# A change to a kernel

A Trainium2 kernel in raw Bass. Each change is traced through the code before it is run; then its result is given, and at the end why.

## The inputs

From the reference program:

~~~python
D_MODEL = 1024
BATCH = 1
SEQ = 512
DEPTH = 1
D_MIX = D_MODEL
ATTN_HEAD_DIM = 64
ATTN_HEADS = (D_MIX // 2) // ATTN_HEAD_DIM
ATTN_KV_HEADS = 2
ATTN_WIDTH = ATTN_HEADS * ATTN_HEAD_DIM
ATTN_KV_WIDTH = ATTN_KV_HEADS * ATTN_HEAD_DIM
WINDOW = 128
BLOCK = 128
ROPE_THETA = 10000.0
GLA_HEADS = 4
GLA_WIDTH = D_MIX - ATTN_WIDTH
GLA_DV = GLA_WIDTH // GLA_HEADS
GLA_DK = GLA_DV // 2
GLA_QK_WIDTH = GLA_HEADS * GLA_DK
GLA_GATE_RANK = 16
GLA_GATE_TAU = 16.0
GLA_CHUNK = 64
D_FF = 2816
PLE_DIM = 256
EPS = 1e-6
IN_SIZES = (ATTN_WIDTH, ATTN_KV_WIDTH, ATTN_KV_WIDTH,
            GLA_QK_WIDTH, GLA_QK_WIDTH, GLA_WIDTH, GLA_GATE_RANK, GLA_WIDTH)
D_IN = sum(IN_SIZES)
DEPTH_2 = 2
MEM_LEN = 256
BLOCK_Q = 128
CONV_W = 3
CONV_CH = D_MODEL // 2
DIFF_HEADS = 4
DIFF_HEAD_DIM = 64
DIFF_V_DIM = 2 * DIFF_HEAD_DIM
DIFF_QK = DIFF_HEADS * 2 * DIFF_HEAD_DIM
DIFF_WIDTH = DIFF_HEADS * DIFF_V_DIM
EVEN_IN = 3 * CONV_CH + 2 * DIFF_QK + DIFF_WIDTH
SB_HEADS = 16
def setup_inputs(seed=0):
    out = dict(first_inputs(seed))
    for name, value in second_inputs(seed + 1).items():
        if name != "x":
            out[name + "_2"] = value
    return out
def setup_inputs(seed=0):
    import zlib
    import numpy as np
    out = dict(_drawn_inputs(seed))
    spreads = {}
    factors = {'q_norm': 8.0,
     'k_norm': 7.386,
     'attn_sinks': 8.0,
     'ple_gate_norm': 4.704,
     'norm_xattn_2': 8.0,
     'norm_mem_2': 8.0,
     'norm_ffn_2': 3.997,
     'even_q_gain_2': 7.149,
     'even_k_gain_2': 7.4,
     'even_subln_2': 6.174,
     'x_q_gain_2': 8.0,
     'x_k_gain_2': 8.0}
    for name, (base, spread) in spreads.items():
        noise = np.random.default_rng([zlib.crc32(name.encode()), seed]).standard_normal(out[name].shape)
        drawn = base * np.exp(spread * noise) if base else spread * noise
        out[name] = __import__('jax').numpy.asarray(drawn.astype(out[name].dtype))
    for name, factor in factors.items():
        out[name] = (out[name] * factor).astype(out[name].dtype)
    return out
~~~

## The kernel

This version passes the check below. Parts that the changes do not touch are left out, as marked.

~~~python
from contextlib import ExitStack
import concourse.bass as bass
import numpy as np
from concourse import mybir
P = 128
SEQ = 512
D = 1024
KT = D // P
DFF = 2816
FT = DFF // P
EPS = 1e-6
NEG = -1e30
TILES = 16
SLAB = TILES * P
NB = SEQ // P
MEM = 256
# ... lines 17 to 20 left out
AX = mybir.AxisListType.X
GROUPS = [8, 8, 6]
DOWN = KT // 2
MLP_SLABS = sum(GROUPS) + DOWN * len(GROUPS)
MIX1_SLABS = 10
MIX1_FIRST = 6
EVEN_SLABS = 12
EVEN_FIRST = 6
ODD_SLABS = 12
CROSS_SLABS = 12
# ... lines 31 to 34 left out
AT_PLE = AT_MLP2 + MLP_SLABS + 1
AT_EVEN = AT_PLE + DOWN
AT_CROSS0 = AT_EVEN + EVEN_SLABS + DOWN
AT_CONV0 = AT_CROSS0 + CROSS_SLABS + DOWN
AT_ODD = AT_CONV0 + MLP_SLABS
AT_CROSS1 = AT_ODD + ODD_SLABS + DOWN
AT_CONV1 = AT_CROSS1 + CROSS_SLABS + DOWN
SLABS = AT_CONV1 + MLP_SLABS
PIECES = 4
TRI = 10 * P
FAR = 3 * P
UNITS = [(3, 2), (1,), (0,)]
UNIT_COLUMNS = [FAR, 3 * P, 4 * P]
UNIT_AT = [0, FAR, FAR + 3 * P]
M1C = 2 * SEQ + 2 * P
RANK = 16
# ... lines 51 to 53 left out
DIFF_ITEMS = [(h, b) for h in range(4) for b in range(NB)]
CROSS_ITEMS = [(h, half) for h in range(4) for half in range(2)]
SQUARES_MIX1 = 4 + 1 + 4
SQUARES_EVEN = 4 + 4 + 4
SQUARES_CROSS = KT + KT
SQUARES_BEFORE_CROSS = [SQUARES_MIX1 + SQUARES_EVEN, SQUARES_MIX1 + SQUARES_EVEN + SQUARES_CROSS]
# ... lines 60 to 68 left out
    at, ends, i = {}, {}, 0
# ... lines 70 to 83 left out
    at, out = 0, {}
# ... lines 85 to 97 left out
    def done(self, sem):
        k = sem.name
        self.n[k] = self.n.get(k, 0) + 1
        self.eng.wait_ge(sem, self.i * self.per.get(k, 0) + self.n[k])
# ... lines 102 to 109 left out
def build(nc, wstream, gains, conv_w, lam_in, base, rope, later, gla_masks, alibi, gate_up,
          x_in, p_in, mem_in, out):
    ctx = ExitStack()
    with ctx:
        def sb(name, shape, dt=FP32, scope=ctx):
            return scope.enter_context(nc.sbuf_tensor(name, shape, dt))
        def sem(name):
            return ctx.enter_context(nc.semaphore(name))
# ... lines 118 to 126 left out
        with ExitStack() as s:
            h_hi = sb("h_hi", [P, 8, SEQ], FP32R, s)
# ... lines 129 to 134 stand in the diff
                mix_hi = sb("mix_hi", [P, 2, SEQ], FP32R, t)
                mix_lo = sb("mix_lo", [P, 2, SEQ], FP32R, t)
# ... lines 137 to 141 left out
        with ExitStack() as s:
            ev_y = sb("ev_y", [P, 4, SEQ], FP32, s)
            ev_q = sb("ev_q", [P, 4, SEQ], FP32, s)
            ev_k = sb("ev_k", [P, 4, SEQ], FP32, s)
            ev_v = sb("ev_v", [P, NB, SEQ], FP32, s)
        with ExitStack() as s:
# ... lines 148 to 150 left out
            with ExitStack() as t:
                query_hi = sb("query_hi", [P, 2, SEQ], FP32R, t)
                query_lo = sb("query_lo", [P, 2, SEQ], FP32R, t)
# ... lines 154 to 162 left out
        ident = sb("ident", [P, P])[:]
        g_sb = sb("g_sb", [P, GAINS])
        stat = sb("stat", [P, 40])
# ... lines 166 to 169 left out
        sq = sb("sq", [P, 2, SEQ])
# ... lines 171 to 174 left out
        rs_x = sb("rs_x", [P, SEQ])
# ... lines 176 to 179 left out
        sums = sb("sums", [P, SEQ])
        with ExitStack() as s:
            sums_hi = sb("sums_hi", [P, SEQ], FP32R, s)
        tmp = sb("tmp", [P, SEQ])
        ident_r = sb("ident_r", [P, P], FP32R)
        sums_r = sb("sums_r", [P, 2, P], FP32R)
        ones_r, halves_r = sums_r[:, 0, :], sums_r[:, 1, :]
        ones, halves = ones_r.bitcast(FP32), halves_r.bitcast(FP32)
# ... lines 188 to 199 left out
            pl_lo = sb("pl_lo", [P, 2, SEQ], FP32R, s)
        with ExitStack() as s:
# ... lines 202 to 215 stand in the diff
                gl_state = sb("gl_state", [P, NB - 1, 2, P], FP32, t)
                gl_a = sb("gl_a", [P, 2, 8, P], FP32, t)
# ... lines 218 to 230 stand in the diff
            cr_mhi = sb("cr_mhi", [P, KT, MEM], FP32R, s)
            cr_mlo = sb("cr_mlo", [P, KT, MEM], FP32R, s)
            cr_v = sb("cr_v", [P, 2, D], FP32, s)
        with ExitStack() as s:
            od_v = sb("od_v", [P, NB, D], FP32, s)
            od_mask = sb("od_mask", [P, 3, P], FP32, s)
            od_later = sb("od_later", [P, 3, P], FP32R, s)
            od_a = sb("od_a", [P, 2, TRI], FP32, s)
        ps = ctx.enter_context(nc.psum_tensor("ps", [P, 8, SEQ], FP32))
# ... lines 240 to 248 left out
        acc_free = sem("acc_free")
# ... lines 250 to 266 left out
        sq_ready = sem("sq_ready")
        sq_added = sem("sq_added")
        sq_cut = sem("sq_cut")
# ... lines 270 to 272 left out
        v_step = sem("v_step")
# ... lines 274 to 278 left out
        pt_ready = sem("pt_ready")
        pt_copied = sem("pt_copied")
        pv_ready = sem("pv_ready")
        ident_ready = sem("ident_ready")
        band_ready = sem("band_ready")
        slide_copied = sem("slide_copied")
        rot_ready = [sem(f"rot_ready{t}") for t in range(5)]
# ... lines 286 to 292 stand in the diff
        silu_ready = sem("silu_ready")
# ... lines 294 to 327 left out
        aux = {k: sem("landed_" + k) for k in
               ["m1_c", "gup", "gl_mask", "p", "bias", "lam", "mem0", "mem1", "taps0", "taps1", "od_mask"]}
        out_written = sem("out_written")
        SS = 4
        JOB_BANKS = [4, 7]
# ... lines 333 to 342 left out
        def acc(c, j):
            return ps[:, pair_of(c) + j, :]
        def acc_rows(c):
            b = pair_of(c)
            return ps[:, b:b + 2, :].rearrange("p b (r n) -> p (b r) n", r=2)
# ... lines 348 to 361 left out
        def even_parts(i):
# ... lines 363 to 368 stand in the diff
            return ps[:, 4 + 2 * bp:6 + 2 * bp, :].rearrange("p c (a n) -> p (c a) n", n=P)
# ... lines 370 to 381 left out
        def query_bank(job):
            return 6 + job % 2
        def unit_bank(u):
            return [4, 6, pair_of(AT_ODD + ODD_SLABS - 2)][u]
# ... lines 386 to 389 left out
        def unit_parts(t, u):
            at, w = UNIT_AT[u], UNIT_COLUMNS[u]
            if u == 0 and t % 2 == 0:
                tiles = (od_s_even, od_hi_even, od_lo_even)
            else:
                tiles = (od_s, od_hi, od_lo)
            return [tile[:, :, at:at + w] for tile in tiles]
        def head_sums():
            return ps[:, 4:6, 256:512]
        def spread(ap, n):
            return ap.unsqueeze(1).to_broadcast([ap.shape[0], n, ap.shape[1]])
        block = ctx.enter_context(nc.Block())
        @block.sync
        def _(sp):
# ... lines 404 to 445 left out
        def _(pe):
# ... lines 447 to 489 left out
            def sum_squares(tiles, mat=ones, cols=SEQ, bank=None):
                if n["job"] >= 2:
                    pe.wait_ge(rs_ready, n["job"] - 1)
                bank = JOB_BANKS[n["job"] % 2] if bank is None else bank
                for k in range(tiles):
                    pe.wait_ge(sq_ready, n["sq"] + 1)
                    mm_(ps[:, bank, 0:cols], mat, sq[:, n["sq"] % 2, 0:cols],
# ... lines 497 to 509 stand in the diff
            def sum_rows(cols=SEQ, in_parts=True):
# ... lines 511 to 513 left out
                if n["job"]:
                    pe.wait_ge(rs_ready, n["job"])
# ... lines 516 to 631 left out
            def attention(slabs, items, score_parts, p_blocks, outputs, turn_banks, between, scored=None, late=()):
                i0, N, T = n["it"], len(items), len(turn_banks)
                pe.wait_ge(rs_used, n["job"])
                for i in range(N + 3):
                    if i < N:
# ... lines 637 to 640 left out
                        parts = score_parts(i, *items[i])
# ... lines 642 to 657 left out
                    if i >= 3:
                        pe.wait_ge(pt_copied, i0 + i - 2)
# ... lines 660 to 671 left out
            for t in range(2):
                sum_cut(halves_r, mix_parts(t), JOB_BANKS[n["job"] % 2])
            to_positions(c + 3, P + RANK)
            sum_cut(halves_r, mix_parts(0), JOB_BANKS[n["job"] % 2])
# ... lines 676 to 688 stand in the diff
            n["op"] += KT
            def slide_scores(i, t, b):
                lo = max(b - 1, 0) * P
                w = (b + 1) * P - lo
# ... lines 693 to 829 left out
                         ev_k[64 * j:64 * j + 64, h, 0:w], ev_bias[:, h, SEQ - w:SEQ]) for j in range(2)]
# ... lines 831 to 842 stand in the diff
                for j in range(2):
                    o, w = acc(c, j), slice((j * KT + k) * P, (j * KT + k + 1) * P)
                    mm_(o, w_hi[:, c % 4, w], op_hi[:, k, :], start=first, stop=False)
                    mm_(o, w_hi[:, c % 4, w], op_lo[:, k, :], start=False, stop=False)
                    mm = mm_(o, w_lo[:, c % 4, w], op_hi[:, k, :], start=False, stop=last)
                if last:
                    mm.then_inc(slab_done, 1)
            def head_sum(h):
                pe.wait_ge(sq_ready, n["sq"] + 1)
# ... lines 852 to 895 left out
            def cross(at, layer):
# ... lines 897 to 899 left out
                def project_keys(h):
# ... lines 901 to 906 left out
                    for k in range(KT):
                        if h == 0:
                            pe.wait_ge(mem_ready, KT * layer + k + 1)
                        for j in range(2):
# ... lines 911 to 915 left out
                            mm = mm_(o, w_lo[:, c % 4, w], cr_mhi[:, k, :], start=False, stop=(k == KT - 1),
                                     skip_group_check=True)
# ... lines 918 to 949 left out
                job0 = n["job"]
# ... lines 951 to 957 stand in the diff
                n["op"] += KT
# ... lines 959 to 1024 left out
            for d in range(8):
                to_features(AT_ODD + d, wait=(op_ready, n["op"]) if d == 0 else None)
# ... lines 1027 to 1030 left out
            def stick_scores(t, u):
                if t:
                    pe.wait_ge(a_made, 3 * (t - 1) + u + 1)
                for kb in UNITS[u]:
                    b, at = unit_bank(u), block_at(kb)[1]
                    for j in range(2):
# ... lines 1037 to 1057 stand in the diff
                if t >= 2:
                    pe.wait_ge(o_read, t - 1)
                for kb in reversed(range(NB)):
                    (of, at), w = block_at(kb), SEQ - kb * P
                    pe.wait_ge(a_made, 3 * t + of + 1)
# ... lines 1063 to 1073 left out
            pe.wait_ge(acc_free, AT_ODD + ODD_SLABS + 1)
# ... lines 1075 to 1092 left out
        def _(act):
            done = Signals(act).done
            n = {"sq": 0, "job": 0, "tile": 0, "it": 0, "h": 0, "conv": 0, "summed": 0, "xsq": 0, "norm": 0,
                 "used": 0}
# ... lines 1097 to 1142 left out
            def norm_x(name, at, early):
                def high_part(k):
                    f_(op_hi[:, k, :], x[:, k, :], ACT.Copy, scale=gcol(name, k)).then_inc(op_hi_ready, 1)
                def updated(k):
                    if at:
                        act.wait_ge(acc_free, at - DOWN + k // 2 + 3)
                    else:
                        act.wait_ge(x_landed[k // 2], 16)
                for k in range(KT - 4):
                    updated(k)
                    if early:
                        high_part(k)
                    square_sum(x[:, k, :])
                if at:
                    high(at + 2)
                for k in range(KT - 2):
                    if not early:
                        n["used"] += 1
                        act.wait_ge(op_used, n["used"])
                    if k >= KT - 4:
                        updated(k)
                    if k >= KT - 4 or not early:
                        high_part(k)
                    if k >= KT - 4:
                        square_sum(x[:, k, :])
                if not early:
                    n["used"] += 1
                for k in range(KT - 2, KT):
                    updated(k)
                    high_part(k)
                for k in range(KT - 2, KT):
                    square_sum(x[:, k, :])
# ... lines 1175 to 1245 left out
            def exponentials(it, s, width, sinks=None, ring=3):
                act.wait_ge(m_ready, it + 1)
                st = 10 * (it % 3)
                for j in range(2):
                    o = s[:, it % ring, j, 0:width]
                    ins = f_(o, scores_of(it, j, width), ACT.Exp, bias=stat[:, st + 2 + j:st + 3 + j], scale=0.125,
                             accum_out=stat[:, st + 4 + j:st + 5 + j])
                    if sinks is not None:
                        ins = f_(stat[:, st + 6 + j:st + 7 + j], gcol("sinks", sinks + j), ACT.Exp,
                                 bias=stat[:, st + 2 + j:st + 3 + j])
                ins.then_inc(e_ready, 1)
            def copy_turned(it, pt, width, banks):
                act.wait_ge(pt_ready, it + 1)
                if it - n["it"] >= 2:
# ... lines 1260 to 1265 stand in the diff
                    if i in ahead:
                        ahead[i]()
# ... lines 1268 to 1312 left out
            for t in range(2):
# ... lines 1314 to 1324 stand in the diff
            f_(sp, m1_la[:].rearrange("p a n -> p (a n)"), ACT.Abs).then_inc(a_step, 1)
            done(a_step)
            f_(sp, sp, ACT.Exp, scale=-1.0).then_inc(a_step, 1)
# ... lines 1328 to 1337 left out
            def to_end(t):
                if t == 0:
                    act.wait_ge(gl_e_ready, 1)
                for b in range(NB):
                    at = slice(b * P, (b + 1) * P)
                    ins = f_(m1_la[:, t, at], m1_b[:, t, at], ACT.Exp, scale=-1.0,
# ... lines 1344 to 1433 left out
            for h in range(4):
                ins = f_(ev_bias[:, h, :], ev_s[:, h // 2, h % 2, :], ACT.Copy)
            ins.then_inc(bias_ready, 1)
# ... lines 1437 to 1444 left out
            f_(stat[:, 32:34], stat[:, 32:34], ACT.Exp).then_inc(lam_exps, 1)
# ... lines 1446 to 1448 left out
            def last_rms():
                inverse_rms(P, bank=4)
            def memory_and_weights():
                load_memory(0)
# ... lines 1453 to 1459 stand in the diff
                       15: lambda: square_made(ev_q[:, 2, :])})
            square_made(ev_q[:, 3, :])
            inverse_rms(P, bank=5)
            memory_high(0)
            high(AT_EVEN + EVEN_SLABS + 3)
# ... lines 1465 to 1467 left out
            def cross(at, layer):
                def square_keys(h):
                    for k in range(2):
                        square_made(cr_k[:, 2 * h + k, :], at + KEY_SLABS[h])
                def inverse_rms_query():
                    inverse_rms(2 * P, SEQ, 2, query_bank(n["job"]))
                norm_x(f"x{layer}", at, False)
                high(at + 3)
                inverse_rms_x()
                square_keys(0)
                high(at + 4)
                high(at + 5)
                for h in range(4):
                    if h == 0:
                        inverse_rms(2 * P, MEM, 2, query_bank(n["job"]))
                    else:
                        inverse_rms_query()
                    for k in range(2):
                        square_made(cr_q[:, 2 * h + k, :], at + QUERY_SLABS[h])
                    high(at + QUERY_SLABS[h] + 4)
                i0, N = n["it"], len(CROSS_ITEMS)
                for i in range(N + 1):
                    if i < N:
                        it = i0 + i
                        act.wait_ge(m_ready, it + 1)
                        st = 10 * (it % 3)
                        for j in range(2):
                            ins = f_(cr_s[:, it % 2, j, :], ps[:, 4 + i % 2, j * MEM:(j + 1) * MEM], ACT.Exp,
                                     bias=stat[:, st + 2 + j:st + 3 + j], scale=(2 * P) ** -0.5,
                                     accum_out=stat[:, st + 4 + j:st + 5 + j])
                        ins.then_inc(e_ready, 1)
                        if i == 0:
                            inverse_rms_query()
                        if i in CROSS_SUMS:
                            inverse_rms(2 * P, MEM, 2, 2 - keys_bank(at) if CROSS_SUMS[i][1] else keys_bank(at))
                    if i - 1 in CROSS_ENDS:
                        high(at + CROSS_ENDS[i - 1] + 4)
                    if i >= 1:
                        copy_turned(i0 + i - 1, cr_pt, 4 * P, [6, 7])
                    if i < N and CROSS_BESIDE[i][0] == "keys":
                        square_keys(CROSS_BESIDE[i][1])
                n["it"] += N
                for d in range(1, DOWN - 1):
                    high(at + CROSS_SLABS + d + 3)
# ... lines 1512 to 1556 left out
        def _(dve):
# ... lines 1558 to 1572 left out
                ins = v.scalar_tensor_tensor(dst, src, gain, rs[:, n["job"] % 2, 0:cols], ALU.mult, ALU.mult)
# ... lines 1574 to 1599 left out
            def cut_sums():
                hi, lo = sums_parts()
                v.tensor_copy(hi, sums[:]).then_inc(v_step, 1)
                done(v_step)
                v.tensor_tensor(lo, sums[:], hi.bitcast(FP32), ALU.subtract).then_inc(sums_cut, 1)
                done(sums_cut)
            def cut_squares(src, parts):
                hi, lo = parts
                v.tensor_copy(hi, src).then_inc(v_step, 1)
                done(v_step)
                v.tensor_tensor(lo, src, hi.bitcast(FP32), ALU.subtract).then_inc(sq_cut, 1)
                done(sq_cut)
            def cut_square_of(at_sq, parts):
                dve.wait_ge(sq_ready, at_sq + 1)
                cut_squares(sq[:, at_sq % 2, :], parts)
            def rs_to_columns():
                on_diagonal = tmp[:].rearrange("p (b n) -> p b n", b=NB)
                v.tensor_tensor(on_diagonal, rs_x[:].rearrange("p (b n) -> p b n", b=NB), spread(ident, NB),
                                ALU.mult).then_inc(v_step, 1)
# ... lines 1619 to 1625 stand in the diff
                    add_squares(k)
                if not early:
                    for k in range(KT - 4):
                        low_part(name, k)
                for k in range(KT - 4, KT - 2):
                    low_part(name, k)
                    add_squares(k)
# ... lines 1633 to 1640 stand in the diff
            def use_rs_x():
                n["norm"] += 1
                dve.wait_ge(rs_x_ready, n["norm"])
            def rs_rows(rows, n_cols, c0=0):
                return rs_col[:, c0:c0 + rows].unsqueeze(2).to_broadcast([P, rows, n_cols])
# ... lines 1646 to 1648 left out
            def onto_x(c, d, off=0, half=1.0):
                dve.wait_ge(slab_done, off + (c + 1))
                for j in range(2):
                    ins = v.scalar_tensor_tensor(x[:, 2 * d + j, :], acc(c, j), half, x[:, 2 * d + j, :],
                                                 ALU.mult, ALU.add)
                    if j:
                        ins.then_inc(acc_free, 1)
# ... lines 1656 to 1659 left out
            def keep(c, dsts, scale=None):
                dve.wait_ge(slab_done, c + 1)
                for j, dst in enumerate(dsts):
                    rows = dst.shape[0]
                    if scale is None:
                        ins = v.tensor_tensor(dst, acc(c, j)[0:rows, :], rs_x[0:rows, :], ALU.mult)
                    else:
                        ins = v.scalar_tensor_tensor(dst, acc(c, j), scale, rs_x[:], ALU.mult, ALU.mult)
                    if j == len(dsts) - 1:
                        ins.then_inc(acc_free, 1)
                        done(acc_free)
                    else:
                        ins.then_inc(v_step, 1)
                        done(v_step)
            def keep_rows(c, dst, cols=256):
                dve.wait_ge(slab_done, c + 1)
                v.tensor_tensor(dst, acc_rows(c)[:, :, 0:cols], rs_rows(NB, cols), ALU.mult).then_inc(acc_free, 1)
                done(acc_free)
            def low(c, off=0):
                if c >= SLABS:
                    return
# ... lines 1681 to 1687 stand in the diff
                        low(c + d + 3)
                    if beside is not None:
                        beside(d)
                def last():
                    onto_x(c + DOWN - 1, DOWN - 1, 0, scale)
                if name is None:
                    for j in range(2):
                        k = KT - 2 + j
                        if j:
                            dve.wait_ge(slab_done, SLABS)
                        else:
                            dve.wait_ge(half_done, 1)
# ... lines 1700 to 1706 stand in the diff
                    if conv:
                        v.tensor_tensor(u_buf[:, 0, :], acc(c, 0), rs_x[:], ALU.mult).then_inc(scaled_ready, 1)
                        done(scaled_ready)
                        v.tensor_tensor(u_buf[:, 1, :], acc(c, 1), rs_x[:], ALU.mult).then_inc(acc_free, 1)
                        done(acc_free)
                        for j in range(2):
# ... lines 1713 to 1716 left out
                            v.scalar_tensor_tensor(buf[:, 1:SEQ], u[:, 0:SEQ - 1], w1, buf[:, 1:SEQ],
                                                   ALU.mult, ALU.add).then_inc(v_step, 1)
                            done(v_step)
                            v.scalar_tensor_tensor(buf[:, 2:SEQ], u[:, 0:SEQ - 2], w0, buf[:, 2:SEQ],
                                                   ALU.mult, ALU.add).then_inc(v_step if j else conv_ready, 1)
# ... lines 1722 to 1880 left out
            dve.wait_ge(aux["m1_c"], 16)
# ... lines 1882 to 1894 stand in the diff
            low(c + 6)
            rotated(4)
            dve.wait_ge(gate_ready, 1)
            for t in range(2):
                v.tensor_scalar(m1_la[:, t, :], ps[:, 5 + t, :], gcol("gate_b", t), None,
                                ALU.add).then_inc(z_ready, 1)
                done(z_ready)
            dve.wait_ge(slab_done, c + 5)
            v.tensor_tensor(m1_v[:], acc_rows(c + 4)[:, :, 0:P], rs_rows(NB, P), ALU.mult).then_inc(v_step, 1)
# ... lines 1904 to 2087 left out
            low(AT_EVEN + 2)
            use_rs_x()
            c = AT_EVEN
# ... lines 2091 to 2103 stand in the diff
                for back in (1, 2):
                    v.scalar_tensor_tensor(y[:, back:SEQ], u[:, 0:SEQ - back], tap[2 - back],
                                           y[:, back:SEQ], ALU.mult, ALU.add).then_inc(v_step, 1)
                    done(v_step)
            def scale_gated(d):
                for t in range(2 * d, 2 * d + 2):
                    v.tensor_tensor(ev_y[:, t, :], ev_y[:, t, :], rs_x[:], ALU.mult).then_inc(v_step, 1)
                    done(v_step)
            def out_gate(d):
                c = AT_EVEN + EVEN_FIRST
                dve.wait_ge(slab_done, c + 4 + d + 1)
                for j in range(2):
                    t = 2 * d + j
                    ins = v.tensor_tensor(ev_y[:, t, :], ev_y[:, t, :], acc(c + 4 + d, j), ALU.mult)
                    if j:
                        ins.then_inc(acc_free, 1)
# ... lines 2120 to 2124 left out
            for d in range(5):
# ... lines 2126 to 2137 left out
                low(c + d + 3)
            keep_rows(c + 5, ev_v[:, :, 256:512])
# ... lines 2140 to 2149 stand in the diff
            neg_lam = stat[:, 34:35]
            v.tensor_tensor(neg_lam, stat[:, 33:34], stat[:, 32:33], ALU.subtract).then_inc(v_step, 1)
            done(v_step)
            v.tensor_scalar(neg_lam, neg_lam, -LAM0, None, ALU.add).then_inc(v_step, 1)
            done(v_step)
            v.tensor_scalar(stat[:, 35:36], gcol("subln"), 1.0 - LAM0, None, ALU.mult).then_inc(v_step, 1)
# ... lines 2156 to 2162 left out
            def diff_out(it, i):
                h, b = DIFF_ITEMS[i]
                if b == NB - 1:
                    dve.wait_ge(pv_ready, it + 1)
# ... lines 2167 to 2191 left out
                      outs_first=True)
            low(AT_EVEN + EVEN_SLABS + 2)
# ... lines 2194 to 2201 stand in the diff
                    v.tensor_tensor(cr_k[:, 2 * h:2 * h + 2, :], ps[:, keys_bank(at), :].rearrange("p (a n) -> p a n", a=2),
                                    spread(rs_mem[:], 2), ALU.mult).then_inc(acc_free, 1)
                    done(acc_free)
                def keep_values(h):
                    c = at + VALUE_SLABS[h]
                    dve.wait_ge(slab_done, c + 1)
                    v.tensor_tensor(cr_v[:, :, h * 256:(h + 1) * 256],
                                    ps[:, 2 - keys_bank(at), :].rearrange("p (a n) -> p a n", a=2),
                                    rs_rows(2, 256, NB), ALU.mult).then_inc(acc_free, 1)
# ... lines 2211 to 2214 left out
                def add_pair(h):
                    at_sq = SQUARES_BEFORE_CROSS[layer] + 2 * h + 2
                    a, b = sq[:, at_sq % 2, :], sq[:, 1 - at_sq % 2, :]
                    dve.wait_ge(sq_ready, at_sq + 2)
                    v.tensor_tensor(a, a, b, ALU.add).then_inc(sq_added if h == 3 else v_step, 1)
                    done(sq_added if h == 3 else v_step)
                    if h < 3:
# ... lines 2222 to 2234 stand in the diff
                    if h == 0:
                        norm_keys(0)
# ... lines 2237 to 2241 left out
                for i in range(N + 3):
                    it = i0 + i
                    if i >= 3 and CROSS_ITEMS[i - 3][1]:
# ... lines 2245 to 2247 left out
                        for d in range(2):
                            if h == 3 and d == 0:
                                dve.wait_ge(head_half, layer + 1)
                            else:
                                dve.wait_ge(pv_ready, it - 2)
                            bank = 4 + d if h == 3 else (keys_bank(at) if d else 2 - keys_bank(at)) + 1
# ... lines 2254 to 2269 left out
                    if i < N:
# ... lines 2271 to 2273 left out
                        if what == "keys":
                            keep_keys(g)
                        elif i in CROSS_ENDS:
                            keep_values(g)
                    if i - 1 in CROSS_ENDS:
# ... lines 2279 to 2285 stand in the diff
            use_rs_x()
            for d in range(4):
                keep(AT_ODD + d, [od_q[:, 2 * d, :], od_q[:, 2 * d + 1, :]], scale=0.125)
                low(AT_ODD + d + 3)
# ... lines 2290 to 2294 left out
            def softplus(t, u):
                buf, hi, lo = unit_parts(t, u)
# ... lines 2297 to 2299 left out
                v.tensor_copy(hi, buf).then_inc(v_step, 1)
                done(v_step)
                v.tensor_tensor(lo, buf, hi.bitcast(FP32), ALU.subtract).then_inc(softplus_cut, 1)
# ... lines 2303 to 2322 left out
            for t in range(KT - 1):
                operand(t, od_q[:, t, :])
# ... lines 2325 to 2332 stand in the diff
    kt = w.shape[0] // P
    out = []
    for c in columns:
        t = np.zeros((w.shape[0], P), w.dtype)
# ... lines 2337 to 2388 left out
def lay_out(i):
# ... lines 2390 to 2411 left out
    def cross(l):
        kv = i["x_w_kv_2"][l]
        first = [None] * CROSS_SLABS
        for where, of in ((KEY_SLABS, _features(kv[:, :D])), (VALUE_SLABS, _positions(kv[:, D:])),
                          (QUERY_SLABS, _features(i["x_w_q_2"][l]))):
            for at, slab in zip(where, of):
                first[at] = slab
        return first + _features(i["x_w_out_2"][l])
# ... lines 2420 to 2429 left out
    cols = {
# ... lines 2431 to 2447 left out
    taps = np.stack([w.reshape(3, 2, FT, P).transpose(3, 2, 1, 0).reshape(P, -1) for w in i["ffn_conv_2"]])
    base, rope, later, gla, alibi = _shape_constants()
    turned = lambda a: np.ascontiguousarray(a.reshape(a.shape[0], -1, P).transpose(2, 1, 0)).reshape(P, -1)
    return {
# ... lines 2452 to 2458 stand in the diff
    import concourse.bacc as _bacc
# ... lines 2460 to 2472 left out
~~~

## The check

Each version is built for the chip and then run in the instruction-level simulator with its race detector on. The run must end, and the outputs must be finite and agree with the reference within bounds. A version can fail by a data race, a semaphore race, a deadlock, NaN or inf, wrong values, a read of memory that it has not written, or a refusal by the build. The simulator fills memory that was never written with NaN and refuses most reads of bytes that still belong to an earlier tile.

## Change 1, to the kernel above

~~~diff
--- before.py
+++ after.py
@@ -129,6 +129,10 @@
             h_lo = sb("h_lo", [P, 8, SEQ], FP32R, s)
         with ExitStack() as s:
             m1_gq = sb("m1_gq", [P, 2, SEQ], FP32, s)
+            with ExitStack() as t:
+                gup_parts = sb("gup_parts", [3 * RANK, 2, P], FP32R, t)
+                rank_parts = sb("rank_parts", [3 * RANK, SEQ], FP32R, t)
+                m1_glr = sb("m1_glr", [P, NB, 3, RANK], FP32, t)
             m1_gk = sb("m1_gk", [P, 2, SEQ], FP32, s)
             m1_gv = sb("m1_gv", [P, NB, SEQ], FP32, s)
             with ExitStack() as t:
@@ -202,14 +206,13 @@
             m1_q = sb("m1_q", [P, 4, SEQ], FP32, s)
             gl_end = sb("gl_end", [P, 2, NB], FP32, s)
             with ExitStack() as t:
-                m1_gup = sb("m1_gup", [16, 2, P], FP32, t)
+                m1_gup = sb("m1_gup", [3 * RANK, 2, P], FP32, t)
                 m1_k = sb("m1_k", [P, SEQ], FP32, t)
                 m1_band = sb("m1_band", [P, 2 * P], FP32R, t)
                 m1_v = sb("m1_v", [P, NB, P], FP32, t)
                 m1_s = sb("m1_s", [P, 3, 2, 2 * P], FP32, t)
                 m1_pt = sb("m1_pt", [P, 2, 4 * P], FP32, t)
                 m1_c = sb("m1_c", [P, M1C], FP32, t)
-                m1_glr = sb("m1_glr", [P, NB, RANK], FP32, t)
             with ExitStack() as t:
                 gl_q = sb("gl_q", [P, 2, SEQ], FP32, t)
                 gl_k = sb("gl_k", [P, 2, SEQ], FP32, t)
@@ -218,13 +221,13 @@
                 gl_pad = sb("gl_pad", [P, 2 * P], FP32, t)
                 gl_mask = sb("gl_mask", [P, (MASKED - 1) * P // 4], FP32, t)
         with ExitStack() as s:
-            ev_c = sb("ev_c", [P, 2, SEQ], FP32, s)
+            ev_c = sb("ev_c", [P, SEQ], FP32, s)
             with ExitStack() as t:
                 ev_ring = sb("ev_ring", [P, 2, 2, SEQ], FP32, t)
                 even_hi = sb("even_hi", [P, 2, SEQ], FP32R, t)
                 even_lo = sb("even_lo", [P, 2, SEQ], FP32R, t)
             ev_s = sb("ev_s", [P, 3, 2, SEQ], FP32, s)
-            ev_pt = sb("ev_pt", [P, 2, SEQ], FP32, s)
+            ev_pt = sb("ev_pt", [P, NB * (NB - 1) * P + P], FP32, s)
             ev_bias = sb("ev_bias", [P, 4, SEQ], FP32R, s)
             ev_lam = sb("ev_lam", [P, 4, 64], FP32, s)
         with ExitStack() as s:
@@ -286,7 +289,10 @@
         rot_read = sem("rot_read")
         glr_ready = sem("glr_ready")
         glr_turned = sem("glr_turned")
-        glr_kept = sem("glr_kept")
+        gup_rounded = sem("gup_rounded")
+        gup_cut = sem("gup_cut")
+        glr_rounded = sem("glr_rounded")
+        glr_cut = sem("glr_cut")
         gate_ready = sem("gate_ready")
         z_ready = sem("z_ready")
         soft_ready = sem("soft_ready")
@@ -363,6 +369,8 @@
             return even_hi[:, i % 2, :], even_lo[:, i % 2, :]
         def mix_parts(i):
             return mix_hi[:, i % 2, :], mix_lo[:, i % 2, :]
+        def key_parts():
+            return query_hi[:, 1, 0:MEM], query_lo[:, 1, 0:MEM]
         def query_parts(h):
             return query_hi[:, h % 2, :], query_lo[:, h % 2, :]
         def gl_raw(bp):
@@ -497,13 +505,13 @@
                         start=(k == 0), stop=(k == tiles - 1)).then_inc(sq_summed, 1)
                     n["sq"] += 1
                 n["job"] += 1
-            def sum_cut(mat, parts, bank, count=1):
+            def sum_cut(mat, parts, bank, count=1, cols=SEQ):
                 n["cut"] += 1
                 pe.wait_ge(sq_cut, n["cut"])
                 if n["job"] >= 2:
                     pe.wait_ge(rs_ready, n["job"] - 1)
                 for i, part in enumerate(parts):
-                    mm = mm_(ps[:, bank, :], mat, part, start=(i == 0), stop=(i == 1))
+                    mm = mm_(ps[:, bank, 0:cols], mat, part, start=(i == 0), stop=(i == 1))
                 mm.then_inc(sq_summed, count)
                 n["sq"] += count
                 n["job"] += 1
@@ -676,13 +684,14 @@
             def turn_ranks():
                 pe.wait_ge(glr_ready, 1)
                 for b in range(NB):
-                    mm = nc.tensor.transpose(ps[0:RANK, 6, b * P:(b + 1) * P], m1_glr[:, b, :], ident)
+                    mm = nc.tensor.transpose(ps[0:3 * RANK, 6, b * P:(b + 1) * P],
+                                             m1_glr[:, b, :, :].rearrange("p a n -> p (a n)"), ident)
                 mm.then_inc(glr_turned, 1)
             def gates():
-                pe.wait_ge(aux["gup"], 16)
-                pe.wait_ge(glr_kept, 1)
+                pe.wait_ge(gup_cut, 1)
+                pe.wait_ge(glr_cut, 1)
                 for t in range(2):
-                    mm = mm_(ps[:, 5 + t, :], m1_gup[:, t, :], sums[0:RANK, :], start=True, stop=True)
+                    mm = mm_(ps[:, 5 + t, :], gup_parts[:, t, :], rank_parts[:], start=True, stop=True)
                 mm.then_inc(gate_ready, 1)
             to_positions(c + 4, beside={0: turn_ranks, 2: gates})
             to_features(c + 5)
@@ -831,12 +840,15 @@
             def diff_blocks(it, h, b):
                 return [ev_s[:, it % 3, 0, a * P:(a + 1) * P] for a in range(b + 1)]
             def diff_out(it, h, b):
-                if b == 0 and h >= 1:
+                if b < NB - 1:
+                    return
+                if h >= 1:
                     pe.wait_ge(tile_ready, TILES_DIFF + h)
-                for a in range(b + 1):
-                    mm = mm_(ps[:, 1, b * P:(b + 1) * P], ev_v[:, a, h * P:(h + 1) * P],
-                             ev_pt[:, it % 2, a * P:(a + 1) * P], start=(a == 0), stop=(a == b))
-                mm.then_inc(pv_ready, 1)
+                for a in range(NB):
+                    at = a * (NB - 1) * P
+                    mm = mm_(ps[:, 1, a * P:SEQ], ev_v[:, a, h * P:(h + 1) * P], ev_pt[:, at + a * P:at + SEQ],
+                             start=(a == 0), stop=(a == NB - 1), skip_group_check=True)
+                mm.then_inc(pv_ready, NB)
             out_slab = AT_EVEN + EVEN_SLABS
             def out_tile(c, k, first=False, last=False):
                 pe.wait_ge(op_ready, n["op"] + DIFF_OPERANDS.index(k) + 1)
@@ -951,7 +963,7 @@
                 for h in range(4):
                     if h == 0:
                         to_features(at + QUERY_SLABS[h], wait=(op_ready, n["op"]), between=sum_rows)
-                        sum_squares(2, ones, MEM, query_bank(n["job"]))
+                        sum_cut(ones_r, key_parts(), query_bank(n["job"]), 2, MEM)
                     else:
                         to_features(at + QUERY_SLABS[h])
                         sum_cut(ones_r, query_parts(h - 1), query_bank(n["job"]), 2)
@@ -1037,21 +1049,26 @@
                         mm_(ps[:, b + j, at:at + SEQ - kb * P], od_k[64 * j:64 * j + 64, t, kb * P:(kb + 1) * P],
                             od_q[64 * j:64 * j + 64, t, kb * P:SEQ], start=(kb == UNITS[u][0]), stop=False,
                             skip_group_check=True)
-                    for j in range(2):
-                        mm = mm_(ps[:, b + j, at:at + P], ident_r[:], od_later[:, 2, :], start=False, stop=True,
-                                 skip_group_check=True)
+                w = len(UNITS[u]) * P
+                for j in range(2):
+                    mm = mm_(ps[:, b + j, 0:w], ident_r[:], spread(od_later[:, 2, :], len(UNITS[u])), start=False,
+                             stop=True, skip_group_check=True)
                 mm.then_inc(z_done, 1)
             def stick_exponent(t, u):
                 pe.wait_ge(softplus_cut, 3 * t + u + 1)
                 for j in range(2):
+                    _, hi, lo = unit_parts(t, u)
+                    for part in (hi, lo):
+                        mm_(ps[:, unit_bank(u) + j, 0:UNIT_COLUMNS[u]], od_later[:, 0, :], part[:, j, :],
+                            start=False, stop=True, skip_group_check=True)
                     for kb in UNITS[u]:
                         z = block_at(kb)[1]
-                        for b in range(kb, NB):
+                        for b in range(kb + 1, NB):
                             (of, at), w = block_at(b), SEQ - b * P
                             a0 = z + (b - kb) * P
                             _, hi, lo = unit_parts(t, of)
                             for part in (hi, lo):
-                                mm = mm_(ps[:, unit_bank(u) + j, a0:a0 + w], od_later[:, 0 if b == kb else 1, :],
+                                mm = mm_(ps[:, unit_bank(u) + j, a0:a0 + w], od_later[:, 1, :],
                                          part[:, j, at:at + w], start=False, stop=True, skip_group_check=True)
                 mm.then_inc(arg_ready, 1)
             def stick_out(t):
@@ -1260,6 +1277,15 @@
                     act.wait_ge(pv_ready, it - 1)
                 f_(pt[:, it % 2, 0:width], ps[:, banks[it % len(banks)], 0:width], ACT.Copy
                    ).then_inc(pt_copied, 1)
+            def copy_turned_blocks(it, h, b):
+                act.wait_ge(pt_ready, it + 1)
+                if b == 0 and h >= 1:
+                    act.wait_ge(pv_ready, it)
+                n_ = (NB - 1) * P
+                at = P if b == NB - 1 else 0
+                blocks = ev_pt[:, at:at + NB * n_].rearrange("p (a n) -> p a n", n=n_)
+                f_(blocks[:, 0:b + 1, b * P - at:(b + 1) * P - at],
+                   ps[:, 0, 0:(b + 1) * P].rearrange("p (a n) -> p a n", n=P), ACT.Copy).then_inc(pt_copied, 1)
             def attention(N, exps, copies, c, between, beside={}, ahead={}):
                 i0 = n["it"]
                 for i in range(N + 2):
@@ -1314,11 +1340,13 @@
                 inverse_rms(64)
             act.wait_ge(aux["m1_c"], 16)
             f_(m1_band[:], m1_c[:, 2 * SEQ:M1C], ACT.Copy).then_inc(band_ready, 1)
+            act.wait_ge(aux["gup"], 16)
+            f_(gup_parts[:], m1_gup[:], ACT.Copy).then_inc(gup_rounded, 1)
             square_made(m1_k[:], c + 2)
             high(c + 6)
             inverse_rms(64)
             act.wait_ge(glr_turned, 1)
-            f_(sums[0:RANK, :], ps[0:RANK, 6, :], ACT.Copy).then_inc(glr_kept, 1)
+            f_(rank_parts[:], ps[0:3 * RANK, 6, :], ACT.Copy).then_inc(glr_rounded, 1)
             high(c + 7)
             act.wait_ge(z_ready, 2)
             sp = sq[:].rearrange("p a n -> p (a n)")
@@ -1453,7 +1481,7 @@
                 high(AT_EVEN + EVEN_SLABS + 2)
             attention(len(DIFF_ITEMS),
                       lambda it, i: exponentials(it, ev_s, (DIFF_ITEMS[i][1] + 1) * P),
-                      lambda it, i: copy_turned(it, ev_pt, (DIFF_ITEMS[i][1] + 1) * P, [0]),
+                      lambda it, i: copy_turned_blocks(it, *DIFF_ITEMS[i]),
                       c + EVEN_FIRST, DIFF_WEIGHTS,
                       {8: head_rms, 12: head_rms, 16: last_rms, 17: memory_and_weights},
                       {7: lambda: square_made(ev_q[:, 0, :]), 11: lambda: square_made(ev_q[:, 1, :]),
@@ -1619,7 +1647,7 @@
                 done(v_step)
                 v.tensor_reduce(rs_col[:, 0:NB], on_diagonal, AX, ALU.add).then_inc(v_step, 1)
                 done(v_step)
-            def norm_x(name, update, early=False, first_low=None):
+            def norm_x(name, update, early=False, ahead=None):
                 for k in range(KT - 4):
                     if early:
                         low_part(name, k)
@@ -1633,8 +1661,8 @@
                 update()
                 for k in range(KT - 2, KT):
                     low_part(name, k)
-                if first_low is not None:
-                    low(first_low)
+                if ahead is not None:
+                    ahead()
                 for k in range(KT - 2, KT):
                     add_squares(k)
                 cut_sums()
@@ -1681,7 +1709,7 @@
                 dve.wait_ge(w_hi_ready, off + (c + 1))
                 v.tensor_tensor(w_lo[:, c % 4, :], w_raw[:, c % 2, :], w_hi[:, c % 4, :].bitcast(FP32),
                                 ALU.subtract).then_inc(w_ready, 1)
-            def update_and_norm(c, name, scale=1.0, early=False, first=0, beside=None, first_low=None):
+            def update_and_norm(c, name, scale=1.0, early=False, first=0, beside=None, ahead=None):
                 for d in range(DOWN - 1):
                     onto_x(c + d, d, 0, scale)
                     if d >= first:
@@ -1700,7 +1728,7 @@
                         v.scalar_tensor_tensor(x[:, k, :], acc(SLABS - 1, j), scale, x[:, k, :], ALU.mult, ALU.add
                                                ).then_inc(acc_free if j else half_kept, 1)
                 else:
-                    norm_x(name, last, early, first_low)
+                    norm_x(name, last, early, ahead)
             def mlp(at, name, conv=False, scale=0.5, emb=False):
                 def up(c, f, i):
                     dve.wait_ge(slab_done, 12 * i + (c + 1))
@@ -1882,13 +1910,24 @@
             for t in range(2):
                 rotated(t)
             dve.wait_ge(slab_done, c + 4)
-            v.tensor_tensor(m1_glr[:], acc_rows(c + 3)[:, :, P:P + RANK], rs_rows(NB, RANK), ALU.mult
-                            ).then_inc(glr_ready, 1)
+            dve.wait_ge(gup_rounded, 1)
+            v.tensor_tensor(gup_parts[0:RANK], m1_gup[0:RANK], gup_parts[0:RANK].bitcast(FP32), ALU.subtract
+                            ).then_inc(gup_cut, 1)
+            done(gup_cut)
+            for a in range(3):
+                ins = v.tensor_tensor(m1_glr[:, :, a, :], acc_rows(c + 3)[:, :, P:P + RANK], rs_rows(NB, RANK),
+                                      ALU.mult)
+            ins.then_inc(glr_ready, 1)
             done(glr_ready)
             v.tensor_tensor(m1_gv[:, :, 3 * P:4 * P], acc_rows(c + 3)[:, :, 0:P], rs_rows(NB, P),
                             ALU.mult).then_inc(acc_free, 1)
             done(acc_free)
             low(c + 5)
+            dve.wait_ge(glr_rounded, 1)
+            lows = slice(2 * RANK, 3 * RANK)
+            v.tensor_tensor(rank_parts[lows, :], ps[lows, 6, :], rank_parts[lows, :].bitcast(FP32), ALU.subtract
+                            ).then_inc(glr_cut, 1)
+            done(glr_cut)
             rotated(2)
             head_norm([m1_k[:]], [gcol("k")])
             rotated(3)
@@ -2091,13 +2130,13 @@
             def convolve(d):
                 c = AT_EVEN + EVEN_FIRST
                 dve.wait_ge(slab_done, c + d + 1)
-                v.tensor_tensor(ev_c[:, 0, :], acc(c + d, 0), rs_x[:], ALU.mult).then_inc(v_step, 1)
+                v.tensor_tensor(tmp[:], acc(c + d, 0), rs_x[:], ALU.mult).then_inc(v_step, 1)
                 done(v_step)
-                v.tensor_tensor(ev_c[:, 1, :], acc(c + d, 1), rs_x[:], ALU.mult).then_inc(acc_free, 1)
+                v.tensor_tensor(ev_c[:], acc(c + d, 1), rs_x[:], ALU.mult).then_inc(acc_free, 1)
                 done(acc_free)
-                v.tensor_tensor(ev_c[:, 1, :], ev_c[:, 0, :], ev_c[:, 1, :], ALU.mult).then_inc(v_step, 1)
+                v.tensor_tensor(ev_c[:], tmp[:], ev_c[:], ALU.mult).then_inc(v_step, 1)
                 done(v_step)
-                u, y = ev_c[:, 1, :], ev_y[:, d, :]
+                u, y = ev_c[:], ev_y[:, d, :]
                 tap = [gcol("econv", 3 * d + t) for t in range(3)]
                 v.tensor_scalar(y, u, tap[2], None, ALU.mult).then_inc(v_step, 1)
                 done(v_step)
@@ -2140,10 +2179,10 @@
             low(c + 8)
             dve.wait_ge(aux["lam"], 16)
             pairs = ev_lam[:].rearrange("p (a b) n -> p a b n", b=2)
-            v.tensor_tensor(ev_c[:, 0, 0:P].rearrange("p (a n) -> p a n", a=2), pairs[:, :, 0, :],
+            v.tensor_tensor(ev_c[:, 0:P].rearrange("p (a n) -> p a n", a=2), pairs[:, :, 0, :],
                             pairs[:, :, 1, :], ALU.mult).then_inc(v_step, 1)
             done(v_step)
-            v.tensor_reduce(stat[:, 32:34], ev_c[:, 0, 0:P].rearrange("p (a n) -> p a n", a=2), AX,
+            v.tensor_reduce(stat[:, 32:34], ev_c[:, 0:P].rearrange("p (a n) -> p a n", a=2), AX,
                             ALU.add).then_inc(lam_sums, 1)
             done(lam_sums)
             dve.wait_ge(lam_exps, 1)
@@ -2194,8 +2233,7 @@
             scale_head(3)
             operand(7, ev_q[:, 3, :])
             memory_low(0)
-            update_and_norm(AT_EVEN + EVEN_SLABS, "x0", first_low=AT_CROSS0 + 2)
-            def cross(at, layer):
+            def cross(of, at, layer):
                 def keep_keys(h):
                     c = at + KEY_SLABS[h]
                     dve.wait_ge(slab_done, c + 1)
@@ -2222,13 +2260,22 @@
                         cut_squares(a, query_parts(h))
                 def norm_queries(h):
                     head_norm([cr_q[:, 2 * h + k, :] for k in range(2)], [gcol(f"xq{layer}", k) for k in range(2)])
-                if layer == 0:
-                    use_rs_x()
-                keep_keys(0)
+                def first_keys():
+                    if layer == 0:
+                        use_rs_x()
+                    keep_keys(0)
+                    low(at + 2)
+                update_and_norm(of, f"x{layer}", ahead=first_keys)
                 keep_values(0)
                 low(at + 3)
                 use_rs_x()
                 low(at + 4)
+                at_sq = SQUARES_BEFORE_CROSS[layer]
+                a, b = sq[:, at_sq % 2, 0:MEM], sq[:, 1 - at_sq % 2, 0:MEM]
+                dve.wait_ge(sq_ready, at_sq + 2)
+                v.tensor_tensor(a, a, b, ALU.add).then_inc(v_step, 1)
+                done(v_step)
+                cut_squares(a, key_parts())
                 low(at + 5)
                 for h in range(4):
                     keep(at + QUERY_SLABS[h], [cr_q[:, 2 * h, :], cr_q[:, 2 * h + 1, :]])
@@ -2279,7 +2326,7 @@
                         low(at + CROSS_ENDS[i - 1] + 4)
                 n["it"] += N
                 update_and_norm(at + CROSS_SLABS, f"f{layer}", first=1)
-            cross(AT_CROSS0, 0)
+            cross(AT_EVEN + EVEN_SLABS, AT_CROSS0, 0)
             dve.wait_ge(aux["taps0"], 16)
             mlp(AT_CONV0, "mix1", True, 1.0)
             low(AT_ODD + 2)
@@ -2325,8 +2372,7 @@
             dve.wait_ge(stick_ready, PAIRS)
             operand(KT - 1, ps[:, stick_bank(PAIRS - 1), :])
             memory_low(1)
-            update_and_norm(AT_ODD + ODD_SLABS, "x1", first_low=AT_CROSS1 + 2)
-            cross(AT_CROSS1, 1)
+            cross(AT_ODD + ODD_SLABS, AT_CROSS1, 1)
             dve.wait_ge(aux["taps1"], 16)
             mlp(AT_CONV1, None, True, 1.0)
 def _tiles(w, columns):
@@ -2452,7 +2498,7 @@
         "wstream": np.stack(slabs), "gains": gains, "conv_w": taps,
         "lam": np.broadcast_to(i["even_lambda_2"][0].reshape(1, 256), (P, 256)),
         "base": base, "rope": rope, "later": later, "gla_masks": gla, "alibi": alibi,
-        "gate_up": i["gla_w_gate_up"][0].reshape(16, 2, P),
+        "gate_up": np.tile(i["gla_w_gate_up"][0].reshape(RANK, 2, P), (3, 1, 1)),
         "x": turned(i["x"][0]), "p": turned(i["p"][0, 0]), "mem": turned(i["mem_2"][0]),
     }
 def kernel(**inputs):
~~~

### Trace

**Step 1, the hunks in order.**
- `gup_parts`, `rank_parts` and `m1_glr` become a nested scope between `m1_gq` and `m1_gk`. `m1_gup` grows to 48 partitions.
- `ev_c` loses one of its two rows; `ev_pt` becomes 1664 columns.
- Semaphore `glr_kept` gives way to `gup_rounded`, `gup_cut`, `glr_rounded`, `glr_cut`.
- `key_parts()` names slot 1 of `query_hi`/`query_lo`; `sum_cut` gains `cols`.
- `turn_ranks` and `gates` use 48 rows, banks 5 and 6.
- PE `diff_out` runs once per head, bank 1, and adds `NB` to `pv_ready`.
- Cross query 0: key squares go through `sum_cut`.
- Stick scores: one mask matmul per unit and `j`; the exponent's own-block terms are merged.
- ACT: `copy_turned_blocks`, two rounding copies.
- DVE: `ahead` replaces `first_low`; rank splitting; `convolve` uses `tmp`; `cross` calls `update_and_norm` itself.
- Host: `gate_up` tiled three times.

**Step 2, rank scope bytes.** `gup_parts` takes 1024 bytes, `rank_parts` 2048, `m1_glr` 4·3·16·4 = 768: 3840 in all, inside the 4096 of `m1_gk`. Could `m1_gk` be written while they live? Attention q fills c and c+1, k is in c+2, and c+3 and c+4 are position slabs, so the earliest feature slab for it is c+5. PE issues `gates` inside c+4, and matmuls complete in program order, so a DVE write after `slab_done` of c+5 follows the reads. The older `h_hi` bytes were last read by PE before the mixer slabs; `glr` writes wait for `slab_done` c+4, and the ACT copy follows mixer sums by PE.

**Step 3, rank arithmetic.** ACT rounds all 48 rows of `gup_parts`; DVE then replaces rows 0:16 by `m1_gup - hi`, giving (lo, hi, hi). `rank_parts` is rounded from bank 6, then rows 32:48 become the remainder, giving (hi, hi, lo). The contraction yields lo·hi + hi·hi + hi·lo, a proper three-term product. The host tile supplies 48 rows. Both SBUF inputs of the first subtract start at partition 0; the second has one PSUM and one SBUF input, each at 32. This meets the one-PSUM-input rule of the Trainium skill's PSUM page.

**Step 4, rank waits.** ACT waits `aux["gup"]` and signals `gup_rounded`; DVE waits that before reading `m1_gup`, so the removed PE wait is covered. The three `m1_glr` writes signal on the last, on a FIFO engine. PE transposes, ACT copies after `glr_turned`, DVE reads bank 6 after `glr_rounded`, PE rewrites bank 6 after `glr_cut`. No two engines overlap there.

Can DVE's `glr_rounded` wait close a cycle? ACT first needs `inverse_rms(64)` for k, hence PE's `sum_cut` for k, hence a DVE cut of the k square. The hunk's DVE lines from `rotated(0)` to `rotated(3)` contain no explicit cut; it is either in the unprinted lines earlier or inside `rotated`, whose body is left out. PE also performs that `sum_cut` before c+4 and `turn_ranks`. A cut placed earlier gives no cycle; this rests on unseen lines.

**Step 5, even layout.** New offsets from the scope base: `ev_c` 0..2048, `ev_s` to 14336, `ev_pt` to 20992, `ev_bias` to 29184, `ev_lam` to 30208. Growth is 512 bytes; the overall total cannot be formed. `cr_mlo` occupies 8192..16384 and now meets `ev_pt`. Does `memory_low(0)` overwrite it too soon? It follows `scale_head(3)` in DVE order, and `diff_out` waited `pv_ready, it + 1` for item 15, after PE's last read. `cr_mhi` covers `ev_s` slot 0 and half of slot 1; ACT writes it after the last turned copy, so the transposes have read `ev_s`.

**Step 6, `ev_pt` indices.** For b=0: columns 0:128. For b=1: a·384+128, giving 128 and 512. For b=2: 256, 640, 1024. For b=3, `at` = 128 and the local column is 256, giving 384, 768, 1152, 1536. PE reads 0:512, 512:896, 1024:1280, 1536:1664. Every read block is written, none is shared, and the end is 1664.

**Step 7, `pv_ready`.** With i0 the prior count, the value jumps to i0+4 after item 3 and i0+16 after item 15. ACT at item 4 waits `it` = i0+4; DVE at item 3 waits i0+4. They agree. At item 4 ACT waits for PE output 3. PE's step 6 waits `pt_copied` i0+4, which is items 0 to 3, so item 4's copy is not needed there. The place of the turns lies in left-out lines; a turn at distance two is consistent with the printed waits.
Bank 1: a=0 starts over 0:512, then 128:512, 256:512 and 384:512 accumulate on set bits. `tile_ready` is still waited before the first write of each later head.

**Step 8, `tmp` in `convolve`.** `tmp` shares bytes with `sums_hi`, which PE reads. `use_rs_x()` at AT_EVEN precedes the convolution, so PE has finished `sum_rows`. The next `cut_sums` is later on DVE. Writes are separated by `done`.

**Step 9, key squares.** For layer 0 `at_sq` = 21: `a` is slot 1, `b` slot 0. DVE waits `sq_ready` 23, adds, cuts; PE sums and raises `sq_summed` by 2. ACT's first query square comes after `inverse_rms(2 * P, MEM, ...)`, which depends on that sum, so the slots are not overwritten. Slot 1 of the query parts is next cut at h=1, later still. PE takes cuts as key, query 0, query 1; DVE issues the same sequence. Query 3 uses `sq_added`, not a cut.

**Step 10, `ahead`.** `keep_keys(0)` now precedes `cut_sums`. Does PE need those sums for key slab 0? `sum_rows` is `between` in query 0's slab; keys use memory operands, whose low parts `memory_low` made. Weights `at` were lowered at d=1. The `acc_free` order is unchanged: slab of+3, then keys. For layer 0, `use_rs_x()` needs the memory row norm; ACT's `cross` contains only one `inverse_rms_x`, so the memory one must precede `norm_x`, whose high parts DVE has already awaited. No cycle appears.

**Step 11, stick.** With kb=3 at 0:128 and kb=2 at 128:384, the diagonals fill 0:256, exactly `w`. `block_at` is left out, but `UNIT_COLUMNS` and `start` on kb=3 fit this. The source is a broadcast [P,2,128] against an output [P,256]: equal counts, though the builder's shape test is unseen. Own-block terms use identical columns in part and bank: 384, 384, 512. The remaining loop gives (2,3), (1,2), (1,3), (0,1..3), so `mm` is always the last matmul of its unit.

**Step 12, weighing.** No printed line yields a fault. The riskiest new access is the single `ev_pt` read per head against ACT's next copy, closed by `act.wait_ge(pv_ready, it)`. Residual risks are the unseen k-square cut, the space total and the broadcast operand's shape. The expectation is a pass.

Verdict before the run: it passes the check (chance of passing: 82 in 100).

### Result

The version passed the check. It also gave the right result on a Trainium2 chip.

## Why change 1 passed

A near version failed with a data race:

~~~text
RaceCondition: Single-core race (core 0)
WRITE(even_lo) without proper synchronization with prior op WRITE(ev_lam) that updates landed_lam to 16, but this WRITE only waited on landed_lam >= 0. The prior op is SDMA packets on HWDGE queue of Activation (qActDynamicHW) engines 0,1,2,3,4,5,6,7,8,9,10,11,12,13,14,15 (#5 on engine 0).
Prior Instruction I-11953 : ACT DMACopy out=[dt.float32@ev_lam_set:[[256, 128], [1, 256]]] in=[dt.float32@in_lam_dram_set:[[256, 128], [1, 256]]] queue=qActDynamicHW mode=Copy oob_is_err=True cce_op=AluOpType.bypass single_packet=False ant_dge_precooked=True  update:S[landed_lam]+=16
[cut]
~~~

From that version to this one:

~~~diff
--- before.py
+++ after.py
@@ -228,8 +228,7 @@
                 even_lo = sb("even_lo", [P, 2, SEQ], FP32R, t)
             ev_s = sb("ev_s", [P, 3, 2, SEQ], FP32, s)
-            with ExitStack() as t:
-                ev_lam = sb("ev_lam", [P, 4, 64], FP32, t)
             ev_pt = sb("ev_pt", [P, NB * (NB - 1) * P + P], FP32, s)
             ev_bias = sb("ev_bias", [P, 4, SEQ], FP32R, s)
+            ev_lam = sb("ev_lam", [P, 4, 64], FP32, s)
         with ExitStack() as s:
             cr_mhi = sb("cr_mhi", [P, KT, MEM], FP32R, s)
~~~

The easiest place to break is the address of `ev_lam`, which a DMA fills on its own schedule.

From the scope base, `ev_c` ends at 2048. The nested scope puts `ev_ring` at 2048..10240, `even_hi` at 10240..14336 and `even_lo` at 14336..18432. `ev_s` restarts at 2048 and ends at 14336, so `ev_pt` takes 14336..20992 and `ev_bias` 20992..29184. The line `ev_lam = sb("ev_lam", [P, 4, 64], FP32, s)` stands last and gives 29184..30208, clear of `even_lo`.

The near version opened a nested scope before `ev_pt`, so `ev_lam` lay at 14336..15360, inside `even_lo`. Its message names that pair: the DMA `I-11953` raises `landed_lam` to 16, and the write of `even_lo` had waited only for `landed_lam >= 0`. The printed wait, `dve.wait_ge(aux["lam"], 16)`, stands before the lambda product and did not order that write.

The deciding rule comes from code and message together: tensors in closed scopes share bytes, and a write over a DMA's destination must be ordered after that DMA has landed, as a wait on its semaphore does. The Trainium skill's page on DMA says the same of landing: only the full 16 means all data landed. `ev_pt` also overlaps `even_lo`, and the run found no race there.

The trace in hindsight. The forecast was right. Steps 6 and 7 carry most of it: the `ev_pt` blocks and the `pv_ready` counts recount correctly.

Step 5 gives correct offsets but compares them only with `cr_mhi` and `cr_mlo`. It never lays out `even_lo`, at 14336..18432, nor asks when the `ev_lam` DMA lands, and step 12 names another access as riskiest.

Step 9 is false in "PE takes cuts as key, query 0, query 1": `sum_cut(ones_r, query_parts(h - 1), ...)` runs for h = 1, 2 and 3, so query 2 follows as a fourth cut.

Step 4 (the cut of the k square), step 7 (place of the turns) and step 11 (`block_at`) rested on left-out lines. The pass settles these, the space total and the builder's acceptance of the broadcast operand.

To carry over. When tensors in overlaid scopes are resized or moved, add up the offsets of both overlays and check each DMA destination against every tensor it now shares bytes with, looking for what orders any later write of the other tensor after that DMA has landed, as a wait on its semaphore does.
